# Rebalancing engine work and PSUM transpose banks, with the first gate projection moved ahead of the paired projections, in a hybrid MLA and differential attention layer

A Trainium2 kernel in Tile, reviewed for correctness before it was run.

## The reference

~~~python
import math
import jax, jax.numpy as jnp
from jax import lax
import numpy as np
D_MODEL = 1024
BATCH = 1
SEQ = 1024
DEPTH = 1
ROPE_THETA = 500000.0
Q_BLOCK = 128
NORM_EPS = 1e-6
SUBLN_EPS = 1e-5
MLA_HEADS = 4
MLA_NOPE = 128
MLA_ROPE = 64
MLA_V = 128
KV_RANK = 128
MLA_WIDTH = MLA_HEADS * MLA_V
DIFF_HEADS = 4
DIFF_QK = 64
DIFF_V = 2 * DIFF_QK
DIFF_ROPE = DIFF_QK // 4
DIFF_WIDTH = DIFF_HEADS * DIFF_V
MIX_WIDTH = MLA_WIDTH + DIFF_WIDTH
PROJ_SIZES = (
    MLA_HEADS * MLA_NOPE,
    MLA_HEADS * MLA_ROPE,
    KV_RANK,
    MLA_ROPE,
    MLA_WIDTH,
    DIFF_HEADS * 2 * DIFF_QK,
    DIFF_HEADS * 2 * DIFF_QK,
    DIFF_WIDTH,
    DIFF_WIDTH,
)
PROJ_OUT = sum(PROJ_SIZES)
PROJ_SPLITS = tuple(int(s) for s in np.cumsum(PROJ_SIZES)[:-1])
kernel_name = "hybrid_mla_diffattn_parallel_heads"
def rmsnorm(x, g, eps=NORM_EPS):
    xf = x.astype(jnp.float32)
    y = xf * lax.rsqrt(jnp.mean(xf * xf, axis=-1, keepdims=True) + eps)
    return (y * g.astype(jnp.float32)).astype(x.dtype)
def rope_tables(seq, dim):
    inv_freq = ROPE_THETA ** (-jnp.arange(0, dim, 2, dtype=jnp.float32) / dim)
    ang = jnp.arange(seq, dtype=jnp.float32)[:, None] * inv_freq[None, :]
    return jnp.cos(ang), jnp.sin(ang)
def apply_rope(x, cos, sin):
    half = cos.shape[-1]
    shp = (1, x.shape[1]) + (1,) * (x.ndim - 3) + (half,)
    c = cos.reshape(shp).astype(x.dtype)
    s = sin.reshape(shp).astype(x.dtype)
    x1 = x[..., :half]
    x2 = x[..., half:2 * half]
    rot = jnp.concatenate([x1 * c - x2 * s, x2 * c + x1 * s], axis=-1)
    return jnp.concatenate([rot, x[..., 2 * half:]], axis=-1)
def causal_attention(q, k, v, scale):
    B, S, H, Dk = q.shape
    Dv = v.shape[-1]
    nb = S // Q_BLOCK
    qb = q.reshape(B, nb, Q_BLOCK, H, Dk).transpose(1, 0, 2, 3, 4)
    kpos = jnp.arange(S)
    def one_block(args):
        qi, i = args
        s = jnp.einsum('bqhd,bkhd->bhqk', qi, k).astype(jnp.float32) * scale
        qpos = i * Q_BLOCK + jnp.arange(Q_BLOCK)
        mask = kpos[None, :] <= qpos[:, None]
        s = jnp.where(mask[None, None], s, -jnp.inf)
        p = jax.nn.softmax(s, axis=-1).astype(v.dtype)
        return jnp.einsum('bhqk,bkhd->bqhd', p, v)
    out = lax.map(one_block, (qb, jnp.arange(nb)))
    return out.transpose(1, 0, 2, 3, 4).reshape(B, S, H, Dv)
def setup_inputs(seed: int = 0) -> dict:
    key = jax.random.key(seed)
    ks = jax.random.split(key, 14)
    nrm = jax.random.normal
    f32 = jnp.float32
    return {
        "x": nrm(ks[0], (BATCH, SEQ, D_MODEL), f32),
        "ln_pre_g": 1.0 + 0.02 * nrm(ks[1], (DEPTH, D_MODEL), f32),
        "w_in": nrm(ks[2], (DEPTH, D_MODEL, PROJ_OUT), f32) * D_MODEL ** -0.5,
        "kv_norm_g": 1.0 + 0.02 * nrm(ks[3], (DEPTH, KV_RANK), f32),
        "w_uk": nrm(ks[4], (DEPTH, KV_RANK, MLA_HEADS * MLA_NOPE), f32) * KV_RANK ** -0.5,
        "w_uv": nrm(ks[5], (DEPTH, KV_RANK, MLA_HEADS * MLA_V), f32) * KV_RANK ** -0.5,
        "lambda_q1": 0.1 * nrm(ks[6], (DEPTH, DIFF_QK), f32),
        "lambda_k1": 0.1 * nrm(ks[7], (DEPTH, DIFF_QK), f32),
        "lambda_q2": 0.1 * nrm(ks[8], (DEPTH, DIFF_QK), f32),
        "lambda_k2": 0.1 * nrm(ks[9], (DEPTH, DIFF_QK), f32),
        "subln_g": 1.0 + 0.02 * nrm(ks[10], (DEPTH, DIFF_V), f32),
        "w_out": nrm(ks[11], (DEPTH, MIX_WIDTH, D_MODEL), f32) * MIX_WIDTH ** -0.5,
        "ln_post_g": 1.0 + 0.02 * nrm(ks[12], (DEPTH, D_MODEL), f32),
    }
def reference(x, ln_pre_g, w_in, kv_norm_g, w_uk, w_uv, lambda_q1, lambda_k1,
              lambda_q2, lambda_k2, subln_g, w_out, ln_post_g):
    B, S, _ = x.shape
    cos_a, sin_a = rope_tables(S, MLA_ROPE)
    cos_b, sin_b = rope_tables(S, DIFF_ROPE)
    mla_scale = 1.0 / math.sqrt(MLA_NOPE + MLA_ROPE)
    diff_scale = 1.0 / math.sqrt(DIFF_QK)
    for l in range(DEPTH):
        lambda_init = 0.8 - 0.6 * math.exp(-0.3 * l)
        h = rmsnorm(x, ln_pre_g[l])
        proj = h @ w_in[l]
        (q_nope, q_rope, c_kv, k_rope, g_a,
         dq, dk, dv, g_b) = jnp.split(proj, PROJ_SPLITS, axis=-1)
        q_nope = q_nope.reshape(B, S, MLA_HEADS, MLA_NOPE)
        q_rope = apply_rope(q_rope.reshape(B, S, MLA_HEADS, MLA_ROPE), cos_a, sin_a)
        c_kv = rmsnorm(c_kv, kv_norm_g[l])
        k_nope = (c_kv @ w_uk[l]).reshape(B, S, MLA_HEADS, MLA_NOPE)
        v_a = (c_kv @ w_uv[l]).reshape(B, S, MLA_HEADS, MLA_V)
        k_rope = apply_rope(k_rope[:, :, None, :], cos_a, sin_a)
        k_rope = jnp.broadcast_to(k_rope, (B, S, MLA_HEADS, MLA_ROPE))
        q_a = jnp.concatenate([q_nope, q_rope], axis=-1)
        k_a = jnp.concatenate([k_nope, k_rope], axis=-1)
        o_a = causal_attention(q_a, k_a, v_a, mla_scale).reshape(B, S, MLA_WIDTH)
        o_a = o_a * jax.nn.silu(g_a)
        dq = apply_rope(dq.reshape(B, S, DIFF_HEADS, 2, DIFF_QK), cos_b, sin_b)
        dk = apply_rope(dk.reshape(B, S, DIFF_HEADS, 2, DIFF_QK), cos_b, sin_b)
        dv = dv.reshape(B, S, DIFF_HEADS, DIFF_V)
        lam = (jnp.exp(jnp.sum(lambda_q1[l].astype(jnp.float32) * lambda_k1[l].astype(jnp.float32)))
               - jnp.exp(jnp.sum(lambda_q2[l].astype(jnp.float32) * lambda_k2[l].astype(jnp.float32)))
               + lambda_init)
        a1 = causal_attention(dq[..., 0, :], dk[..., 0, :], dv, diff_scale)
        a2 = causal_attention(dq[..., 1, :], dk[..., 1, :], dv, diff_scale)
        o_b = a1 - lam.astype(a1.dtype) * a2
        o_b = rmsnorm(o_b, subln_g[l], SUBLN_EPS) * (1.0 - lambda_init)
        o_b = o_b.reshape(B, S, DIFF_WIDTH) * jax.nn.silu(g_b)
        mixed = jnp.concatenate([o_a, o_b], axis=-1) @ w_out[l]
        x = x + rmsnorm(mixed, ln_post_g[l])
    return x
_drawn_inputs = setup_inputs
def setup_inputs(seed=0):
    import zlib
    import numpy as np
    out = dict(_drawn_inputs(seed))
    spreads = {}
    factors = {'kv_norm_g': 23.955,
     'lambda_q1': 109.512,
     'lambda_k2': 90.168,
     'subln_g': 20.304,
     'ln_post_g': 35.163,
     'lambda_k1': 3.475}
    for name, (base, spread) in spreads.items():
        noise = np.random.default_rng([zlib.crc32(name.encode()), seed]).standard_normal(out[name].shape)
        drawn = base * np.exp(spread * noise) if base else spread * noise
        out[name] = __import__('jax').numpy.asarray(drawn.astype(out[name].dtype))
    for name, factor in factors.items():
        out[name] = (out[name] * factor).astype(out[name].dtype)
    return out
~~~

## The kernel before

This version passed the check below.

Parts that the change does not touch are left out, as marked.

~~~python
from contextlib import ExitStack
import concourse.bass as bass
import concourse.tile as tile
from concourse import mybir
from concourse._compat import with_exitstack
from concourse.masks import make_identity
F32 = mybir.dt.float32
F32R = mybir.dt.float32r
BF16 = mybir.dt.bfloat16
AF = mybir.ActivationFunctionType
ALU = mybir.AluOpType
PSUM = bass.MemoryType.PSUM
DRAM = bass.MemoryType.DRAM
P = 128
T = 1024
KT = 8
H = 4
NB = T // P
SC_A = 192.0 ** -0.5
SC_B = 64.0 ** -0.5
LAM0 = 0.2
NEG = -1e30
MASK_A = [(i + 16) % 32 for i in range(32)]
MASK_B = [(i + 8) % 16 if i < 16 else i for i in range(32)]
class Slots:
    def __init__(self, pool, n, prefix, w=T):
        self.pool, self.free, self.prefix, self.n, self.w = pool, list(range(n)), prefix, 0, w
    def room(self, n):
        return len(self.free) >= n
    def get(self, name, dtype=F32R):
        i = self.free.pop(0)
        self.n += 1
        t = self.pool.tile([P, self.w], dtype, tag=f"{self.prefix}{i}", name=f"{name}_{self.n}")
        return t, i
    def put(self, *tiles):
        for t in tiles:
            self.free.append(t[1])
@with_exitstack
def hybrid_layer_kernel(
    ctx: ExitStack,
    tc: tile.TileContext,
    xT: bass.AP,
    x: bass.AP,
    w0: bass.AP,
    wt: bass.AP,
    wukv: bass.AP,
    wout: bass.AP,
# ... lines 48 to 53 left out
):
    nc = tc.nc
    const = ctx.enter_context(tc.tile_pool(name="const", bufs=1))
    xp = ctx.enter_context(tc.tile_pool(name="xp", bufs=1))
    hinp = ctx.enter_context(tc.tile_pool(name="hinp", bufs=1))
    wp = ctx.enter_context(tc.tile_pool(name="wp", bufs=3))
    pp = ctx.enter_context(tc.tile_pool(name="pp", bufs=1))
    ptp = ctx.enter_context(tc.tile_pool(name="ptp", bufs=1))
    tp = ctx.enter_context(tc.tile_pool(name="tp", bufs=2))
    gp = ctx.enter_context(tc.tile_pool(name="gp", bufs=1))
    nar = ctx.enter_context(tc.tile_pool(name="nar", bufs=4))
    psj = ctx.enter_context(tc.tile_pool(name="psj", bufs=2, space=PSUM))
    pss = ctx.enter_context(tc.tile_pool(name="pss", bufs=2, space=PSUM))
    pst = ctx.enter_context(tc.tile_pool(name="pst", bufs=2, space=PSUM))
    pso = ctx.enter_context(tc.tile_pool(name="pso", bufs=2, space=PSUM))
    drp = ctx.enter_context(tc.tile_pool(name="drp", bufs=1, space=DRAM))
    hin = Slots(hinp, 15, "h")
    prs = Slots(pp, 5, "p")
    g5 = Slots(gp, 5, "g", 512)
    ident = const.tile([P, P], F32, name="ident")
    make_identity(nc, ident)
    sel = const.tile([P, P], F32, name="sel")
    nc.vector.tensor_reduce(
        sel[:, 0:32], ident.rearrange("p (d i) -> p i d", d=4), axis=mybir.AxisListType.X, op=ALU.add
    )
    for d in range(1, 4):
        nc.vector.tensor_copy(sel[:, 32 * d : 32 * d + 32], sel[:, 0:32])
    quad = const.tile([P, 4], F32, name="quad")
    nc.vector.tensor_reduce(quad, ident.rearrange("p (a i) -> p a i", i=32), axis=mybir.AxisListType.X, op=ALU.add)
    nc.vector.tensor_scalar(quad, quad, P * 1e-5, None, ALU.mult)
    nhalf = const.tile([P, 1], F32, name="nhalf")
    nc.vector.memset(nhalf, -0.5)
    first = nar.tile([P, 4], F32, tag="st", name="first", bufs=6)[:, 0:1]
    nc.scalar.activation(first, nhalf, AF.Exp)
    sml = const.tile([P, 10], F32, name="sml")
    def pow_nhalf(o, i, n):
        nc.gpsimd.tensor_tensor(o, i, nhalf.broadcast_to([P, n]), op=ALU.pow)
    def split(hi, lo, src, eng=None):
        nc.scalar.copy(hi, src)
        (eng or nc.vector).tensor_tensor(lo, src, hi.bitcast(F32), op=ALU.subtract)
    xh = [xp.tile([P, T], F32R, tag=f"xh{k}", name=f"xh{k}") for k in range(KT)]
    xl = [xp.tile([P, T], F32R, tag=f"xl{k}", name=f"xl{k}") for k in range(KT)]
    def load_w(src):
        w = src.shape[-1]
        raw = wp.tile([P, 512], F32, tag="wr", name="wr", bufs=2)
# ... lines 99 to 101 left out
    def split_w(raw, w=512, eng=None):
        wh = wp.tile([P, 512], F32R, tag="wh", name="wh")
        wl = wp.tile([P, 512], F32R, tag="wl", name="wl")
        nc.scalar.copy(wh[:, :w], raw[:, :w])
        (eng or nc.gpsimd).tensor_tensor(wl[:, :w], raw[:, :w], wh[:, :w].bitcast(F32), op=ALU.subtract)
        return wh, wl
    acc = [
        [pss.tile([P, 512], F32, tag="s", name="s") for _ in range(2)],
        [pso.tile([P, 512], F32, tag="o", name="o") for _ in range(2)],
        [psj.tile([P, 512], F32, tag="j", name="j") for _ in range(2)],
    ]
    ssq = const.tile([P, NB], F32, name="ssq")
    mask = const.tile([P, 512], BF16, name="mask")
    nc.vector.memset(mask, 0.0)
    warm = pst.tile([P, 512], F32, tag="t", name="warm")
    for i in range(WARM):
        nc.tensor.matmul(warm, mask[:, 0:P], mask, start=True, stop=True)
    tri = tp.tile([P, P], F32, tag="e", name="tri")
    lam = tp.tile([P, 256], F32, tag="e", name="lam")
    x_loads, w_slots = [], [hin.get("wf", F32) for _ in range(KT // 2)]
    korder = [k + 4 * i for k in range(KT // 2) for i in range(2)]
    def load_k(i):
        k = korder[i]
        xr = prs.get("xr", F32)
        raw = w_slots[i // 2][0][:, (i % 2) * 512 : (i % 2) * 512 + 384]
        if i == 0:
            nc.sync.dma_start(xr[0][:, 0:512], xT[0:P, 0:512])
            nc.sync.dma_start(sml, smalls)
            nc.sync.dma_start(raw, w0[k])
            x_loads.append(nc.sync.dma_start(xr[0][:, 512:T], xT[0:P, 512:T]).ins)
        else:
            nc.sync.dma_start(raw, w0[k])
            x_loads.append(nc.sync.dma_start(xr[0], xT[k * P : (k + 1) * P, :]).ins)
        return xr, raw
    def square_x(j):
        slot = hin.get("xn", F32)
        xn = slot[0]
        with tc.issue_after(x_loads[min(j + XLAG, KT - 1)]):
            nc.sync.dma_start(xn, x[j * P : (j + 1) * P, :])
        nc.scalar.activation(xn, xn, AF.Square, accum_out=ssq[:, j : j + 1])
        hin.put(slot)
    tq = [[None] * 4 for _ in range(4)]
    def build_t(k, x0, x1):
# ... lines 145 to 150 left out
        for o, a, b in ((f[0], b12, b11), (f[1], b22, f[0]), (f[2], b22, b12), (f[3], b21, f[1])):
            nc.vector.tensor_tensor(o, a, b, op=ALU.subtract)
        for j in (1, 0, 2, 3):
            t = tq[j][k][0]
            nc.scalar.copy(t[:, 0:512], f[j])
            nc.gpsimd.tensor_tensor(t[:, 512:T], f[j], t[:, 0:512].bitcast(F32), op=ALU.subtract)
        g5.put(*fs)
    xrs = {}
    loaded = load_k(0)
    for i, k in enumerate(korder):
        xr, raw = loaded
        xrs[k] = xr
        if i + 1 < KT:
            loaded = load_k(i + 1)
        if i == 3:
            nc.sync.dma_start(tri, maskd)
            nc.sync.dma_start(lam, lams.partition_broadcast(P))
            nc.vector.tensor_copy(mask[:, 384:], tri)
        halves = [slice(0, 512), slice(512, T)] if i < 2 else [slice(0, T)]
        for hi, cs in enumerate(halves):
            nc.scalar.activation(xh[k][:, cs], xr[0][:, cs], AF.Copy, scale=sml[:, k : k + 1])
            if hi == 0:
                wh = wp.tile([P, 512], F32R, tag="wh", name="wh")
                wl = wp.tile([P, 512], F32R, tag="wl", name="wl")
                eng = nc.vector if i == 0 else nc.gpsimd
                nc.scalar.copy(wh[:, 0:320], raw[:, 0:320])
                eng.tensor_tensor(wl[:, 0:256], raw[:, 0:256], wh[:, 0:256].bitcast(F32), op=ALU.subtract)
                eng.tensor_tensor(wh[:, 320:384], raw[:, 320:384], wh[:, 256:320].bitcast(F32), op=ALU.subtract)
            nc.vector.tensor_scalar(xr[0][:, cs], xr[0][:, cs], sml[:, k : k + 1], None, ALU.mult)
            nc.vector.tensor_tensor(xl[k][:, cs], xr[0][:, cs], xh[k][:, cs].bitcast(F32), op=ALU.subtract)
        if i % 2:
            hin.put(w_slots[i // 2])
        if i >= XLAG:
            square_x(i - XLAG)
        for n in range(2):
            for pi, (a, b) in enumerate(((wh, xh[k]), (wl, xh[k]), (wh, xl[k]))):
                for m in range(3):
                    if m == 2 and pi == 1:
                        continue
                    nc.tensor.matmul(
                        acc[m][n], a[:, m * P : (m + 1) * P], b[:, n * 512 : (n + 1) * 512],
                        start=(i == 0 and pi == 0), stop=(i == KT - 1 and pi == 2),
                    )
        if i == KT - 1:
            for j in range(KT - XLAG, KT):
                square_x(j)
        if i % 2:
            build_t(k - 4, xrs[k - 4][0], xr[0])
            prs.put(xrs[k - 4], xr)
    ld = const.tile([P, 2], F32, name="ld")
    lj = tp.tile([P, 64], F32, tag="sw", name="lj", bufs=1)
    for i in range(2):
        nc.vector.tensor_tensor_reduce(
            lj, lam[:, i * 128 : i * 128 + 64], lam[:, i * 128 + 64 : i * 128 + 128],
            1.0, 0.0, ALU.mult, ALU.add, ld[:, i : i + 1],
        )
    le = const.tile([P, 2], F32, name="le")
    nc.scalar.activation(le, ld, AF.Exp)
    nlam = const.tile([P, 1], F32, name="nlam")
    nc.vector.scalar_tensor_tensor(nlam, le[:, 1:2], -LAM0, le[:, 0:1], op0=ALU.add, op1=ALU.subtract)
    gsub = const.tile([P, 1], F32, name="gsub")
    nc.vector.tensor_scalar(gsub, sml[:, 9:10], 0.5 * (1.0 - LAM0), None, ALU.mult)
    ms = ssq
    nc.vector.tensor_scalar(ms, ssq, 1.0 / T, 1e-6, ALU.mult, ALU.add)
    rstd = const.tile([P, NB], F32, name="rstd")
    pow_nhalf(rstd, ms, NB)
    R = const.tile([P, T], F32, name="R")
    def make_r(n):
        pt = pst.tile([P, 512], F32, tag="t", name="t")
        for j in range(4):
            nc.tensor.transpose(
                pt[:, j * P : (j + 1) * P], rstd[:, 4 * n + j : 4 * n + j + 1].broadcast_to([P, P]), ident
            )
        nc.vector.tensor_copy(R[:, n * 512 : (n + 1) * 512], pt)
    def load_tables(which):
        cr = const.tile([P, T], F32, tag="cr", name=f"cr{which}")
        sr = const.tile([P, T], F32, tag="sr", name=f"sr{which}")
        nc.sync.dma_start(cr, tabs[2 * which])
        nc.sync.dma_start(sr, tabs[2 * which + 1])
        return cr, sr
    def scale_tables(t, n, eng):
        cs = slice(n * 512, (n + 1) * 512)
        nc.vector.tensor_tensor(t[0][:, cs], t[0][:, cs], R[:, cs], op=ALU.mult)
        eng.tensor_tensor(t[1][:, cs], t[1][:, cs], R[:, cs], op=ALU.mult)
    state = {}
    spill = {}
    def store(key, n, *parts):
        if key not in spill:
            spill[key] = [drp.tile([P, T], F32, tag=f"{key}{i}", name=f"sp_{key[0]}{i}") for i in range(len(parts))]
        for d, t in zip(spill[key], parts):
            nc.sync.dma_start(d[:, n * 512 : (n + 1) * 512], t if t.dtype == F32 else t.bitcast(F32))
    def split_store(key, n, e, eng):
        xt = tp.tile([P, 512], F32R, tag="th", name="xt")
        zt = tp.tile([P, 512], F32R, tag="tl", name="zt")
        split(xt, zt, e, eng)
        store(key, n, xt, zt)
    def ev_rot(src, n, key, let):
        cs = slice(n * 512, (n + 1) * 512)
        sw = tp.tile([P, 512], F32, tag="sw", name="sw", bufs=1)
        e = tp.tile([P, 512], F32, tag="e", name="e")
        nc.vector.stream_shuffle(sw, src, MASK_A if key[0] in ("kr", "qr") else MASK_B)
        nc.vector.tensor_tensor(e, src, tab[0][:, cs], op=ALU.mult)
        let()
        nc.gpsimd.tensor_tensor(sw, sw, tab[1][:, cs], op=ALU.mult)
        nc.vector.tensor_tensor(e, e, sw, op=ALU.add)
        split_store(key, n, e, nc.vector)
        yield
    def ev_kr(ps, n):
        t = g5.get("krt", F32)
        nc.scalar.copy(t[0][0:64, :], ps[64:P, :])
        nc.scalar.copy(t[0][64:P, :], ps[0:64, :])
        nc.vector.tensor_tensor(t[0], t[0], ps, op=ALU.add)
        yield from ev_rot(t[0], n, ("kr", 0), lambda: g5.put(t))
    def ev_g(ps, n, key, let=None):
        cs = slice(n * 512, (n + 1) * 512)
        e = tp.tile([P, 512], F32, tag="e", name="e")
        nc.vector.tensor_tensor(e, ps, R[:, cs], op=ALU.mult)
        th = tp.tile([P, 512], F32, tag="sw", name="sw", bufs=1)
        nc.scalar.activation(th, e, AF.Tanh, scale=0.5)
        g = tp.tile([P, 512], F32, tag="th", name="g")
        nc.vector.scalar_tensor_tensor(g, th, 1.0, e, op0=ALU.add, op1=ALU.mult)
        store(key, n, g)
        yield
    def transposes(pt, e):
        for j in range(4):
            nc.tensor.transpose(pt[:, j * P : (j + 1) * P], e[:, j * P : (j + 1) * P], ident)
    def ev_c(ps, n):
        slot = g5.get("ce", F32)
        e = slot[0]
        nc.scalar.copy(e, ps)
        yield
        pt = pst.tile([P, 512], F32, tag="t", name="t")
        transposes(pt, e)
        rs = rstd[:, 4 * n : 4 * n + 4]
        cc = nar.tile([P, 8], F32, tag="c1", name="c1", bufs=1)
        c1, c2 = cc[:, 0:4], cc[:, 4:8]
        sq = tp.tile([P, 512], F32, tag="sw", name="sqc", bufs=1)
        for j in range(4):
            nc.scalar.activation(
                sq[:, j * P : (j + 1) * P], pt[:, j * P : (j + 1) * P], AF.Square, accum_out=c1[:, j : j + 1]
            )
        nc.vector.tensor_tensor(c2, rs, rs, op=ALU.mult)
        nc.vector.scalar_tensor_tensor(c1, c1, 1.0 / P, c2, op0=ALU.mult, op1=ALU.mult)
        nc.vector.tensor_scalar(c1, c1, 1e-6, None, ALU.add)
        rc = c2
        pow_nhalf(rc, c1, 4)
        nc.vector.tensor_tensor(rc, rc, rs, op=ALU.mult)
        for j in range(4):
            nc.vector.tensor_scalar(
                e[:, j * P : (j + 1) * P], pt[:, j * P : (j + 1) * P], rc[:, j : j + 1], None, ALU.mult
            )
        split_store(("cn", 0), n, e, nc.gpsimd)
        yield
        yield
        pt = pst.tile([P, 512], F32, tag="t", name="t")
        transposes(pt, e)
        g5.put(slot)
        xt = tp.tile([P, 512], F32R, tag="th", name="xt")
        zt = tp.tile([P, 512], F32R, tag="tl", name="zt")
        nc.scalar.activation(xt, pt, AF.Copy, scale=sml[:, 8:9])
        nc.vector.scalar_tensor_tensor(
            zt, pt, sml[:, 8:9], xt.bitcast(F32), op0=ALU.mult, op1=ALU.subtract
        )
        store(("cT", 0), n, xt, zt)
    def load_uk():
        raw = load_w(wukv[:, 0:512])
        u = [ptp.tile([P, 512], F32R, tag=tag, name="uk") for tag in ("ph0", "pl0")]
        nc.scalar.copy(u[0], raw)
        nc.gpsimd.tensor_tensor(u[1], raw, u[0].bitcast(F32), op=ALU.subtract)
        state["uk"] = u
    def ev_qn(src, n, key, let):
        cs = slice(n * 512, (n + 1) * 512)
        h = key[1]
        qh = tp.tile([P, 512], F32R, tag="th", name="qh")
        ql = tp.tile([P, 512], F32R, tag="tl", name="ql")
        split(qh, ql, src)
        let()
        yield
        pa = pst.tile([P, 512], F32, tag="t", name="t")
        us = slice(h * P, (h + 1) * P)
        for i, (a, b) in enumerate(((0, qh), (1, qh), (0, ql))):
            nc.tensor.matmul(pa, state["uk"][a][:, us], b, start=(i == 0), stop=(i == 2))
        e = tp.tile([P, 512], F32, tag="e", name="e")
        nc.vector.tensor_tensor(e, pa, R[:, cs], op=ALU.mult)
        split_store(key, n, e, nc.vector)
    def ev_dv(src, n, key, let):
        cs = slice(n * 512, (n + 1) * 512)
        slot = g5.get("dve", F32)
        nc.vector.tensor_tensor(slot[0], src, R[:, cs], op=ALU.mult)
        let()
        yield
        pt = pst.tile([P, 512], F32, tag="t", name="t")
        transposes(pt, slot[0])
        g5.put(slot)
        split_store(key, n, pt, nc.vector)
    ev = {"qr": ev_rot, "dk": ev_rot, "dq": ev_rot, "dv": ev_dv, "qn": ev_qn}
    ready = set()
    done = set()
    scratch = drp.tile([2 * H, P, T], F32, name="scratch")
    MM = 0.2135
    def filler():
        t0 = 2 * len(PAIRS)
        raws = [load_w(wt[t0, g]) for g in range(2)]
        for ti, key in enumerate(GATES):
            ws = [split_w(r) for r in raws]
            if ti + 1 < len(GATES):
                raws = [load_w(wt[t0 + ti + 1, g]) for g in range(2)]
            for n in range(2):
                ps = psj.tile([P, 512], F32, tag="j", name="j")
                for k in range(KT):
                    wh, wl = ws[k // 4]
                    c = slice((k % 4) * P, (k % 4 + 1) * P)
                    for pi, (a, b) in enumerate(((wh, xh[k]), (wh, xl[k]), (wl, xh[k]))):
                        nc.tensor.matmul(
                            ps, a[:, c], b[:, n * 512 : (n + 1) * 512],
                            start=(k == 0 and pi == 0), stop=(k == KT - 1 and pi == 2),
                        )
                    if k % 2 == 1 and k < KT - 1:
                        yield 6 * MM
                for _ in ev_g(ps, n, key):
                    pass
                ready.add((*key, n))
                yield 6 * MM
        gpb = const.tile([P, T], F32, tag="cr", name="gpb")
        nc.sync.dma_start(gpb, gpost.partition_broadcast(P))
        order = [*range(H, 2 * H), *range(H)]
        wo = {}
        for i, k in enumerate(order):
            wo[k] = (
                xp.tile([P, T], F32R, tag=f"xh{i}", name=f"woh{k}"),
                xp.tile([P, T], F32R, tag=f"xl{i}", name=f"wol{k}"),
            )
        for i in range(2 * KT):
            n, k = divmod(i, KT)
            k = order[k]
            cs = slice(n * 512, (n + 1) * 512)
            tag = ("wr", "wh", "wl", "wh", "wl", "wr", "wh", "wl")[i % 8]
            wr = wp.tile([P, 512], F32, tag=tag, name="wor", bufs=2 if tag == "wr" else 3)
            nc.sync.dma_start(wr, wout[k * P : (k + 1) * P, cs])
            nc.scalar.copy(wo[k][0][:, cs], wr)
            nc.gpsimd.tensor_tensor(wo[k][1][:, cs], wr, wo[k][0][:, cs].bitcast(F32), op=ALU.subtract)
        yield 0.01
        def can_prep(j):
            return j < NB and j not in parts and (H - 2, j // 2) in done and hin.room(2)
        def prep(j):
            mh, ml = hin.get("mh"), hin.get("ml")
            for g in (1, 0):
                nh = H if g else H - 1
                cs = slice(g * 512, g * 512 + nh * P)
                mr = tp.tile([P, 512], F32, tag="e", name="mr")[:, : nh * P]
                nc.sync.dma_start(
                    mr.rearrange("p (h t) -> p h t", h=nh),
                    scratch[H * g : H * g + nh, :, j * P : (j + 1) * P].rearrange("h p t -> p h t"),
                )
                nc.scalar.copy(mh[0][:, cs], mr)
                nc.vector.tensor_tensor(ml[0][:, cs], mr, mh[0][:, cs].bitcast(F32), op=ALU.subtract)
            parts[j] = mh, ml
        parts = {}
        for j in range(NB):
# ... lines 410 to 421 left out
            y = [wp.tile([P, 512], F32, tag=tag, name="y") for tag in ("wh", "wl")]
            pieces = [(0, 512), (512, T)] if j < NB - 1 else [(0, 512), (512, 768), (768, T)]
            xn = []
            for n in range(2):
                xn.append(tp.tile([P, 512], F32, tag="th", name="xn"))
                nc.sync.dma_start(xn[n], x[j * P : (j + 1) * P, n * 512 : (n + 1) * 512])
            q2, qs, qi = None, nar.tile([P, 8], F32, tag="q", name="q", bufs=2), 0
            for lo, hi in pieces:
                cs, w = slice(lo, hi), hi - lo
                ps = psj.tile([P, 512], F32, tag="j", name="j")
# ... lines 432 to 447 left out
                sq = tp.tile([P, 512], F32, tag="tl", name="sq")
# ... lines 449 to 466 left out
            if j % 4 == 3:
                hin.put(state["m3", j // 4])
            yield 6 * MM
        while True:
            yield None
# ... lines 472 to 490 left out
    def drain(room=5):
        while pend and (room == 5 or not g5.room(room)):
            step()
    raw_t = {}
    def load_pair(i):
        if i < len(PAIRS):
            raw_t[i] = [prs.get("wr", F32) for _ in range(2)]
            for m in range(2):
                for g in range(2):
                    nc.sync.dma_start(raw_t[i][m][0][:, g * 512 : (g + 1) * 512], wt[2 * i + m, g])
    def operands():
        def add(a, b, op, pool, tag, **kw):
            t = pool.tile([P, 512], F32, tag=tag, name="ws", **kw)
            nc.vector.tensor_tensor(t, a, b, op=op)
            return t
        for i in range(len(PAIRS)):
            (a11, a12), (a21, a22) = ((t[0][:, 0:512], t[0][:, 512:T]) for t in raw_t[i])
            yield split_w(a11)
            s1 = add(a21, a22, ALU.add, wp, "wr", bufs=2)
            s2 = add(s1, a11, ALU.subtract, ptp, "ph1")
            yield split_w(s2)
            yield split_w(s1)
            yield split_w(a12)
            s3 = add(a11, a21, ALU.subtract, wp, "wr", bufs=2)
            yield split_w(s3)
            s4 = add(a12, s2, ALU.subtract, ptp, "pl1")
            yield split_w(s4)
            yield split_w(a22)
            prs.put(*raw_t[i])
            load_pair(i + 2)
    ops, wq = operands(), []
    def fetch():
        w = next(ops, None)
        if w is not None:
            wq.append(w)
    def quarter(r, c):
        return [(xh[4 * r + k][:, c * 512 : (c + 1) * 512], xl[4 * r + k][:, c * 512 : (c + 1) * 512]) for k in range(4)]
    def tpart(j):
        return [(t[0][:, 0:512], t[0][:, 512:T]) for t in tq[j]]
    def product(ps, b, start=False):
        fetch()
        wh, wl = wq.pop(0)
        for k, (bh, bl) in enumerate(b):
            c = slice(k * P, (k + 1) * P)
            for pi, (u, v) in enumerate(((wh, bh), (wh, bl), (wl, bh))):
                nc.tensor.matmul(
                    ps, u[:, c], v, start=(start and k == 0 and pi == 0), stop=(k == 3 and pi == 2),
                    skip_group_check=not start,
                )
            if k % 2:
                step()
    def evict(key, n, src, slot=None):
        drain()
        gen = ev[key[0]](src, n, key, lambda: slot and g5.put(slot))
        next(gen)
        pend.append(gen)
    def pair(i):
        k0, k1 = PAIRS[i]
        a = pss.tile([P, 512], F32, tag="s", name="s")
        b = pso.tile([P, 512], F32, tag="o", name="o")
        c = psj.tile([P, 512], F32, tag="j", name="j")
        def total(out, ps, add):
            drain(1)
            nc.vector.tensor_tensor(out[0], ps, add[0], op=ALU.add)
        product(a, quarter(0, 0), True)
        drain(1)
# ... lines 557 to 571 left out
        product(c, quarter(1, 1))
        total(m16, c, m16)
        evict(k0, 1, m16[0], m16)
        product(b, tpart(3))
        total(m1, b, m1)
        evict(k1, 0, m1[0], m1)
    load_pair(0)
    load_pair(1)
    load_uk()
    fetch()
    for n in range(2):
        make_r(n)
    for n in range(2):
        scale_tables(tab, n, nc.gpsimd)
    gc0 = ev_c(acc[0][0], 0)
    next(gc0)
    for _ in ev_g(acc[1][0], 0, ("gb", 0)):
        pass
    for _ in ev_kr(acc[2][0], 0):
        pass
    pend += [gc0, ev_g(acc[1][1], 1, ("gb", 0)), ev_kr(acc[2][1], 1), ev_c(acc[0][1], 1)]
    for i in range(len(PAIRS)):
        pair(i)
        if i == 1:
            drain()
            tab = load_tables(1)
            for n in range(2):
                scale_tables(tab, n, nc.gpsimd)
    drain()
    ready.update((("gb", 0, n) for n in range(2)))
    for j in (1, 0, 2, 3):
        for t in tq[j]:
            t[2].put(t)
    loaded = set()
    loads = [("dk", 0), ("dq", 0), ("dv", 0)]
    loads += [(k, h) for h in range(1, H) for k in ("dk", "dq", "dv")]
    loads += [("cT", 0), ("kr", 0), ("qa", 0), ("qs", 0), ("cn", 0), ("uv", 0)]
    loads += [(k, h) for h in range(1, H) for k in ("qa", "qs")]
    gates = [(k, h, n) for k in ("gb", "ga") for h in range(H) for n in range(2)]
    SIZE = {"dk": 4, "qs": 1, "uv": 1}
    def load_in(kind, h):
        def move(slot, rows, key, part, rows2):
            nc.sync.dma_start(slot[0][rows, :].bitcast(F32), spill[key][part][rows2, :])
        half = [slice(0, 64), slice(64, P)]
        if kind == "dk":
            state["dk", h] = [[hin.get("dkh"), hin.get("dkl")] for _ in range(2)]
# ... lines 618 to 630 left out
        elif kind == "uv":
            state["uv"] = hin.get("uv")
            u = state["uv"][0]
            raw = load_w(wukv[:, 512:T])
            nc.scalar.activation(u[:, 0:512], raw, AF.Copy, scale=sml[:, 8:9])
            nc.vector.scalar_tensor_tensor(
                u[:, 512:T], raw, sml[:, 8:9], u[:, 0:512].bitcast(F32), op0=ALU.mult, op1=ALU.subtract
            )
        else:
# ... lines 640 to 664 left out
    def stage1(hd, p):
        maps, _, _, scale = heads(hd)
        out_ = []
        ls = nar.tile([P, 2 * len(maps)], F32, tag="ls", name="ls", bufs=3)
        for qb in (2 * p, 2 * p + 1):
            n = (qb + 1) * P
            pts = []
            for mi, passes in enumerate(maps):
                slot = prs.get("pr", F32)
                pr = slot[0]
                st = nar.tile([P, 4], F32, tag="st", name="st", bufs=6)
                mx = None
                for c0, w in chunks(n):
                    wm = max(256, w)
                    s = pss.tile([P, 512], F32, tag="s", name="s")
                    for pi, (a, b) in enumerate(passes):
                        nc.tensor.matmul(
                            s[:, :wm], a[:, qb * P : (qb + 1) * P], b[:, c0 : c0 + wm],
                            start=(pi == 0), stop=(pi == len(passes) - 1),
                        )
                    m_ = mask[:, 512 - w :] if c0 + w == n else mask[:, 0:1].broadcast_to([P, w])
                    mx2 = st[:, 0:1] if c0 == 0 else st[:, 1:2]
                    nc.vector.tensor_tensor_reduce(
                        pr[:, c0 : c0 + w], s[:, :w], m_, -scale, 3e38 if mx is None else mx, ALU.add, ALU.min, mx2
                    )
                    mx = mx2
                    if c0 + w < n:
                        yield len(passes) * wm / 512 * MM
                l = ls[:, 2 * mi + qb % 2 : 2 * mi + qb % 2 + 1]
                nc.scalar.activation(pr[:, :n], pr[:, :n], AF.Exp, bias=mx, scale=-1.0, accum_out=l)
                pts.append(slot)
                if mi == 0 and len(maps) == 1:
                    rl = st[:, 2:3]
                    nc.vector.reciprocal(rl, l)
                    nc.scalar.activation(pr[:, :n], pr[:, :n], AF.Copy, scale=rl)
                elif mi == 0:
                    nl = st[:, 2:3]
                    nc.vector.tensor_scalar(nl, l, nlam, None, ALU.mult)
                else:
                    cf = st[:, 3:4]
                    nc.vector.reciprocal(cf, l)
                    nc.vector.tensor_scalar(cf, cf, nl, None, ALU.mult)
                    p1 = pts[0][0]
                    if qb % 2:
                        nc.vector.scalar_tensor_tensor(
                            p1[:, :n], pr[:, :n], cf, p1[:, :n], op0=ALU.mult, op1=ALU.add
                        )
                    else:
                        nc.scalar.activation(pr[:, :n], pr[:, :n], AF.Copy, scale=cf)
                        nc.gpsimd.tensor_tensor(p1[:, :n], p1[:, :n], pr[:, :n], op=ALU.add)
                    prs.put(slot)
                yield len(passes) * wm / 512 * MM
            out_.append(pts[0])
        if len(maps) == 2:
            nc.scalar.activation(ls[:, 0:2], ls[:, 0:2], AF.Square)
        probs[hd, p] = *out_, ls
    def stage2(hd, p):
        pa, pb, ls = probs[hd, p]
        _, vh, vl, _ = heads(hd)
        o = pso.tile([P, 512], F32, tag="o", name="o")
        vf = ptp.tile([P, P], F32, tag="vf", name="vf", bufs=1)
        ks = slice((2 * p + 1) * P, (2 * p + 2) * P)
        nc.gpsimd.tensor_tensor(vf, vh[:, ks].bitcast(F32), vl[:, ks].bitcast(F32), op=ALU.add)
        def trans(g):
            last = g == p
            pt = pst.tile([P, 512], F32, tag="t", name="t")
            blocks = [(pa, 2 * g), (pb, 2 * g), (pb, 2 * g + 1)] if last else [
                (pa, 2 * g), (pb, 2 * g), (pa, 2 * g + 1), (pb, 2 * g + 1)
            ]
            ph = ptp.tile([P, 512], F32R, tag=f"ph{ngr[0] % 2}", name="ph")
            pl = ptp.tile([P, 512], F32R, tag=f"pl{ngr[0] % 2}", name="pl")
            ngr[0] += 1
            for i, b in enumerate(blocks):
                nc.tensor.transpose(pt[:, i * P : (i + 1) * P], b[0][0][:, b[1] * P : (b[1] + 1) * P], ident)
            w = 256 if last else 512
            split(ph[:, :w], pl[:, :w], pt[:, :w])
            if not last:
                return ph, pl, None
            pf = ptp.tile([P, P], F32, tag="pf", name="pf", bufs=1)
            nc.scalar.copy(pf, pt[:, 256:384])
            return ph, pl, pf
        def pv(g, ph, pl, pf):
            for i in range(1 if pf is not None else 2):
                ks = slice((2 * g + i) * P, (2 * g + i + 1) * P)
                for pi, (a, b) in enumerate(((vh, ph), (vl, ph), (vh, pl))):
                    nc.tensor.matmul(
                        o[:, 0:256], a[:, ks], b[:, i * 256 : (i + 1) * 256],
                        start=(g == 0 and i == 0 and pi == 0), stop=False,
                    )
            if pf is not None:
                nc.tensor.matmul(o[:, P:256], vf, pf, start=False, stop=True)
        prev = None
        for g in range(p + 1):
            t = trans(g)
            if g == p:
                prs.put(pa, pb)
            yield 2 * MM
            if prev is not None:
                pv(g - 1, *prev)
                yield 3 * MM
            prev = t
        pv(p, *prev)
        gate = state[("ga", hd) if hd < H else ("gb", hd - H), p // 2]
        gen = (finish_a(hd, p, o, gate) if hd < H else finish_b(hd - H, p, o, gate, ls))
        og = next(gen)
# ... lines 770 to 773 left out
    def fin_tiles(dtype=F32):
        i = nfin[0] % 2 * 256
        nfin[0] += 1
        t = gp.tile([P, 512], dtype, tag=f"g{sms[1]}", name="fin")
# ... lines 778 to 794 left out
    def finish_b(h, p, o, g, ls):
# ... lines 796 to 801 left out
        fn = nar.tile([P, 8], F32, tag="fn", name="fn", bufs=1)
# ... lines 803 to 808 left out
        ss = nar.tile([P, 8], F32, tag="ss", name="ss", bufs=2)
# ... lines 810 to 813 left out
        r8 = nar.tile([P, 8], F32, tag="r8", name="r8", bufs=2)
# ... lines 815 to 895 left out
    after1(*items[0])
    for i, (hd, p) in enumerate(items):
        rate = RATES[i // 4]
        if not require(*inputs2(hd, p)):
            raise RuntimeError("no room")
        nxt = items[i + 1] if i + 1 < len(items) else None
        early = nxt is not None and require(*inputs1(nxt[0]))
        gens, costs = [stage2(hd, p)], [cost2(hd, p)]
        if early:
            gens.append(stage1(*nxt))
            costs.append(cost1(*nxt))
        merge(gens, costs, rate)
        if early:
            after1(*nxt)
        after2(hd, p)
        if nxt is not None and not early:
            if not require(*inputs1(nxt[0])):
                raise RuntimeError("no room")
            merge([stage1(*nxt)], [cost1(*nxt)], 5.0)
            after1(*nxt)
    while later:
        run_later()
        pump(4.0)
    while pump(1.0) is not None:
        pass
FIRST = ("c", "gb", "kr")
PAIRS = (
    (("qr", 0), ("qn", 0)), (("qr", 1), ("qn", 1)), (("qn", 2), ("qn", 3)),
    (("dk", 0), ("dv", 0)), (("dq", 0), ("dv", 1)), (("dk", 1), ("dv", 2)), (("dq", 1), ("dv", 3)),
    (("dk", 2), ("dq", 2)), (("dk", 3), ("dq", 3)),
)
GATES = tuple(("gb", h) for h in range(1, H)) + tuple(("ga", h) for h in range(H))
ORDER = [t for pair in PAIRS for t in pair] + list(GATES)
RATES = (0.6, 0.6, 0.6, 0.6, 0.3, 0.3, 0.3, 3.0)
AHEAD = 5.0
LEAD = 3.5
BRIDGE = 11.0
WARM = 7
XLAG = 2
_INS = ["xT", "x", "w0", "wt", "wukv", "wout", "smalls", "lams", "gpost", "tabs", "mask"]
_OUTS = [((1024, 1024), "float32")]
def _tables(np):
    def table(dim):
# ... lines 939 to 956 left out
def _layout(np, inputs):
# ... lines 958 to 960 left out
    off = np.concatenate([[0], np.cumsum((512, 256, 128, 64, 512, 512, 512, 512, 512))])
    qn, qr, c, kr, ga, dq, dk, dv, gb = off[:9]
    perm = np.concatenate([np.arange(0, 16), np.arange(32, 48), np.arange(16, 32), np.arange(48, 64)])
    ar = np.arange(P)
# ... lines 965 to 991 left out
def kernel(**inputs):
# ... lines 993 to 1000 left out
    for name in _INS:
        a = _np.ascontiguousarray(laid[name])
        arrays[f"in_{name}_dram"] = a
        args.append(nc.dram_tensor(f"in_{name}_dram", a.shape, _mybir.dt.from_np(a.dtype), kind="ExternalInput").ap())
    for i, (shape, dtype) in enumerate(_OUTS):
        dt = _mybir.dt.from_np(_np.dtype(dtype))
        args.append(nc.dram_tensor(f"out_{i}_dram", shape, dt, kind="ExternalOutput").ap())
# ... lines 1008 to 1013 left out
~~~

## The change

The change keeps TensorE busy while the input norm statistics settle. The first deferred gate projection runs in two spare PSUM banks around `make_r`, and it leaves the later filler. The transpose pool becomes two named single-buffer banks, so that the code decides which bank each use takes. Several elementwise steps move from VectorE to ScalarE or GpSimd, the low part of the scaled input is formed in one fused instruction, and the filler pacing constants are retuned for one gate less.

~~~diff
--- before.py
+++ after.py
@@ -63,11 +63,17 @@
     gp = ctx.enter_context(tc.tile_pool(name="gp", bufs=1))
     nar = ctx.enter_context(tc.tile_pool(name="nar", bufs=4))
     psj = ctx.enter_context(tc.tile_pool(name="psj", bufs=2, space=PSUM))
     pss = ctx.enter_context(tc.tile_pool(name="pss", bufs=2, space=PSUM))
-    pst = ctx.enter_context(tc.tile_pool(name="pst", bufs=2, space=PSUM))
+    pst = ctx.enter_context(tc.tile_pool(name="pst", bufs=1, space=PSUM))
     pso = ctx.enter_context(tc.tile_pool(name="pso", bufs=2, space=PSUM))
     drp = ctx.enter_context(tc.tile_pool(name="drp", bufs=1, space=DRAM))
+    turn = [0]
+    def pst_tile(i=None):
+        if i is None:
+            turn[0] += 1
+            i = turn[0] % 2
+        return pst.tile([P, 512], F32, tag=f"t{i}", name="t")
     hin = Slots(hinp, 15, "h")
     prs = Slots(pp, 5, "p")
     g5 = Slots(gp, 5, "g", 512)
     ident = const.tile([P, P], F32, name="ident")
@@ -112,9 +118,9 @@
     ]
     ssq = const.tile([P, NB], F32, name="ssq")
     mask = const.tile([P, 512], BF16, name="mask")
     nc.vector.memset(mask, 0.0)
-    warm = pst.tile([P, 512], F32, tag="t", name="warm")
+    warm = pst_tile(0)
     for i in range(WARM):
         nc.tensor.matmul(warm, mask[:, 0:P], mask, start=True, stop=True)
     tri = tp.tile([P, P], F32, tag="e", name="tri")
     lam = tp.tile([P, 256], F32, tag="e", name="lam")
@@ -175,10 +181,13 @@
                 eng = nc.vector if i == 0 else nc.gpsimd
                 nc.scalar.copy(wh[:, 0:320], raw[:, 0:320])
                 eng.tensor_tensor(wl[:, 0:256], raw[:, 0:256], wh[:, 0:256].bitcast(F32), op=ALU.subtract)
                 eng.tensor_tensor(wh[:, 320:384], raw[:, 320:384], wh[:, 256:320].bitcast(F32), op=ALU.subtract)
-            nc.vector.tensor_scalar(xr[0][:, cs], xr[0][:, cs], sml[:, k : k + 1], None, ALU.mult)
-            nc.vector.tensor_tensor(xl[k][:, cs], xr[0][:, cs], xh[k][:, cs].bitcast(F32), op=ALU.subtract)
+            nc.vector.scalar_tensor_tensor(
+                xl[k][:, cs], xr[0][:, cs], sml[:, k : k + 1], xh[k][:, cs].bitcast(F32),
+                op0=ALU.mult, op1=ALU.subtract,
+            )
+        nc.scalar.activation(xr[0], xr[0], AF.Copy, scale=sml[:, k : k + 1])
         if i % 2:
             hin.put(w_slots[i // 2])
         if i >= XLAG:
             square_x(i - XLAG)
@@ -215,9 +224,9 @@
     rstd = const.tile([P, NB], F32, name="rstd")
     pow_nhalf(rstd, ms, NB)
     R = const.tile([P, T], F32, name="R")
     def make_r(n):
-        pt = pst.tile([P, 512], F32, tag="t", name="t")
+        pt = pst_tile(1)
         for j in range(4):
             nc.tensor.transpose(
                 pt[:, j * P : (j + 1) * P], rstd[:, 4 * n + j : 4 * n + j + 1].broadcast_to([P, P]), ident
             )
@@ -251,9 +260,9 @@
         nc.vector.stream_shuffle(sw, src, MASK_A if key[0] in ("kr", "qr") else MASK_B)
         nc.vector.tensor_tensor(e, src, tab[0][:, cs], op=ALU.mult)
         let()
         nc.gpsimd.tensor_tensor(sw, sw, tab[1][:, cs], op=ALU.mult)
-        nc.vector.tensor_tensor(e, e, sw, op=ALU.add)
+        nc.gpsimd.tensor_tensor(e, e, sw, op=ALU.add)
         split_store(key, n, e, nc.vector)
         yield
     def ev_kr(ps, n):
         t = g5.get("krt", F32)
@@ -278,9 +287,9 @@
         slot = g5.get("ce", F32)
         e = slot[0]
         nc.scalar.copy(e, ps)
         yield
-        pt = pst.tile([P, 512], F32, tag="t", name="t")
+        pt = pst_tile()
         transposes(pt, e)
         rs = rstd[:, 4 * n : 4 * n + 4]
         cc = nar.tile([P, 8], F32, tag="c1", name="c1", bufs=1)
         c1, c2 = cc[:, 0:4], cc[:, 4:8]
@@ -301,9 +310,9 @@
             )
         split_store(("cn", 0), n, e, nc.gpsimd)
         yield
         yield
-        pt = pst.tile([P, 512], F32, tag="t", name="t")
+        pt = pst_tile()
         transposes(pt, e)
         g5.put(slot)
         xt = tp.tile([P, 512], F32R, tag="th", name="xt")
         zt = tp.tile([P, 512], F32R, tag="tl", name="zt")
@@ -325,9 +334,9 @@
         ql = tp.tile([P, 512], F32R, tag="tl", name="ql")
         split(qh, ql, src)
         let()
         yield
-        pa = pst.tile([P, 512], F32, tag="t", name="t")
+        pa = pst_tile()
         us = slice(h * P, (h + 1) * P)
         for i, (a, b) in enumerate(((0, qh), (1, qh), (0, ql))):
             nc.tensor.matmul(pa, state["uk"][a][:, us], b, start=(i == 0), stop=(i == 2))
         e = tp.tile([P, 512], F32, tag="e", name="e")
@@ -338,36 +347,39 @@
         slot = g5.get("dve", F32)
         nc.vector.tensor_tensor(slot[0], src, R[:, cs], op=ALU.mult)
         let()
         yield
-        pt = pst.tile([P, 512], F32, tag="t", name="t")
+        pt = pst_tile()
         transposes(pt, slot[0])
         g5.put(slot)
         split_store(key, n, pt, nc.vector)
     ev = {"qr": ev_rot, "dk": ev_rot, "dq": ev_rot, "dv": ev_dv, "qn": ev_qn}
     ready = set()
     done = set()
     scratch = drp.tile([2 * H, P, T], F32, name="scratch")
     MM = 0.2135
+    def conv(ps, ws, n):
+        for k in range(KT):
+            wh, wl = ws[k // 4]
+            c = slice((k % 4) * P, (k % 4 + 1) * P)
+            for pi, (a, b) in enumerate(((wh, xh[k]), (wh, xl[k]), (wl, xh[k]))):
+                nc.tensor.matmul(
+                    ps, a[:, c], b[:, n * 512 : (n + 1) * 512],
+                    start=(k == 0 and pi == 0), stop=(k == KT - 1 and pi == 2),
+                )
+            if k % 2 == 1 and k < KT - 1:
+                yield
     def filler():
-        t0 = 2 * len(PAIRS)
+        t0 = 2 * len(PAIRS) + 1
         raws = [load_w(wt[t0, g]) for g in range(2)]
-        for ti, key in enumerate(GATES):
+        for ti, key in enumerate(GATES[1:]):
             ws = [split_w(r) for r in raws]
-            if ti + 1 < len(GATES):
+            if ti + 2 < len(GATES):
                 raws = [load_w(wt[t0 + ti + 1, g]) for g in range(2)]
             for n in range(2):
                 ps = psj.tile([P, 512], F32, tag="j", name="j")
-                for k in range(KT):
-                    wh, wl = ws[k // 4]
-                    c = slice((k % 4) * P, (k % 4 + 1) * P)
-                    for pi, (a, b) in enumerate(((wh, xh[k]), (wh, xl[k]), (wl, xh[k]))):
-                        nc.tensor.matmul(
-                            ps, a[:, c], b[:, n * 512 : (n + 1) * 512],
-                            start=(k == 0 and pi == 0), stop=(k == KT - 1 and pi == 2),
-                        )
-                    if k % 2 == 1 and k < KT - 1:
-                        yield 6 * MM
+                for _ in conv(ps, ws, n):
+                    yield 6 * MM
                 for _ in ev_g(ps, n, key):
                     pass
                 ready.add((*key, n))
                 yield 6 * MM
@@ -498,11 +510,11 @@
             for m in range(2):
                 for g in range(2):
                     nc.sync.dma_start(raw_t[i][m][0][:, g * 512 : (g + 1) * 512], wt[2 * i + m, g])
     def operands():
-        def add(a, b, op, pool, tag, **kw):
+        def add(a, b, op, pool, tag, eng=None, **kw):
             t = pool.tile([P, 512], F32, tag=tag, name="ws", **kw)
-            nc.vector.tensor_tensor(t, a, b, op=op)
+            (eng or nc.vector).tensor_tensor(t, a, b, op=op)
             return t
         for i in range(len(PAIRS)):
             (a11, a12), (a21, a22) = ((t[0][:, 0:512], t[0][:, 512:T]) for t in raw_t[i])
             yield split_w(a11)
@@ -510,9 +522,9 @@
             s2 = add(s1, a11, ALU.subtract, ptp, "ph1")
             yield split_w(s2)
             yield split_w(s1)
             yield split_w(a12)
-            s3 = add(a11, a21, ALU.subtract, wp, "wr", bufs=2)
+            s3 = add(a11, a21, ALU.subtract, wp, "wr", nc.gpsimd, bufs=2)
             yield split_w(s3)
             s4 = add(a12, s2, ALU.subtract, ptp, "pl1")
             yield split_w(s4)
             yield split_w(a22)
@@ -574,22 +586,32 @@
         evict(k0, 1, m16[0], m16)
         product(b, tpart(3))
         total(m1, b, m1)
         evict(k1, 0, m1[0], m1)
+    ws = [split_w(load_w(wt[2 * len(PAIRS), g])) for g in range(2)]
     load_pair(0)
     load_pair(1)
+    bridge = [pst_tile(0)]
+    for _ in conv(bridge[0], ws, 0):
+        pass
+    for n in range(2):
+        make_r(n)
+    bridge.append(pst_tile(1))
+    for _ in conv(bridge[1], ws, 1):
+        pass
     load_uk()
     fetch()
-    for n in range(2):
-        make_r(n)
     for n in range(2):
         scale_tables(tab, n, nc.gpsimd)
     gc0 = ev_c(acc[0][0], 0)
     next(gc0)
     for _ in ev_g(acc[1][0], 0, ("gb", 0)):
         pass
     for _ in ev_kr(acc[2][0], 0):
         pass
+    for n in range(2):
+        for _ in ev_g(bridge[n], n, GATES[0]):
+            pass
     pend += [gc0, ev_g(acc[1][1], 1, ("gb", 0)), ev_kr(acc[2][1], 1), ev_c(acc[0][1], 1)]
     for i in range(len(PAIRS)):
         pair(i)
         if i == 1:
@@ -597,9 +619,9 @@
             tab = load_tables(1)
             for n in range(2):
                 scale_tables(tab, n, nc.gpsimd)
     drain()
-    ready.update((("gb", 0, n) for n in range(2)))
+    ready.update(((*k, n) for k in (("gb", 0), GATES[0]) for n in range(2)))
     for j in (1, 0, 2, 3):
         for t in tq[j]:
             t[2].put(t)
     loaded = set()
@@ -698,13 +720,13 @@
                     nc.vector.reciprocal(rl, l)
                     nc.scalar.activation(pr[:, :n], pr[:, :n], AF.Copy, scale=rl)
                 elif mi == 0:
                     nl = st[:, 2:3]
-                    nc.vector.tensor_scalar(nl, l, nlam, None, ALU.mult)
+                    nc.scalar.activation(nl, l, AF.Copy, scale=nlam)
                 else:
                     cf = st[:, 3:4]
                     nc.vector.reciprocal(cf, l)
-                    nc.vector.tensor_scalar(cf, cf, nl, None, ALU.mult)
+                    nc.scalar.activation(cf, cf, AF.Copy, scale=nl)
                     p1 = pts[0][0]
                     if qb % 2:
                         nc.vector.scalar_tensor_tensor(
                             p1[:, :n], pr[:, :n], cf, p1[:, :n], op0=ALU.mult, op1=ALU.add
@@ -726,9 +748,9 @@
         ks = slice((2 * p + 1) * P, (2 * p + 2) * P)
         nc.gpsimd.tensor_tensor(vf, vh[:, ks].bitcast(F32), vl[:, ks].bitcast(F32), op=ALU.add)
         def trans(g):
             last = g == p
-            pt = pst.tile([P, 512], F32, tag="t", name="t")
+            pt = pst_tile()
             blocks = [(pa, 2 * g), (pb, 2 * g), (pb, 2 * g + 1)] if last else [
                 (pa, 2 * g), (pb, 2 * g), (pa, 2 * g + 1), (pb, 2 * g + 1)
             ]
             ph = ptp.tile([P, 512], F32R, tag=f"ph{ngr[0] % 2}", name="ph")
@@ -925,12 +947,12 @@
     (("dk", 2), ("dq", 2)), (("dk", 3), ("dq", 3)),
 )
 GATES = tuple(("gb", h) for h in range(1, H)) + tuple(("ga", h) for h in range(H))
 ORDER = [t for pair in PAIRS for t in pair] + list(GATES)
-RATES = (0.6, 0.6, 0.6, 0.6, 0.3, 0.3, 0.3, 3.0)
+RATES = (0.75, 0.75, 0.75, 0.75, 0.1, 0.1, 0.1, 3.0)
 AHEAD = 5.0
 LEAD = 3.5
-BRIDGE = 11.0
+BRIDGE = 6.0
 WARM = 7
 XLAG = 2
 _INS = ["xT", "x", "w0", "wt", "wukv", "wout", "smalls", "lams", "gpost", "tabs", "mask"]
 _OUTS = [((1024, 1024), "float32")]
~~~

## The check

The check is the build for the chip, then a run in the instruction-level simulator with its race detector on. The run must end, and the outputs must be finite and agree with the reference within bounds. The ways it can end:

A. it passes
B. a data race: two accesses to the same memory (SBUF, PSUM or DRAM) that nothing orders, a PSUM bank conflict among them
C. a semaphore race: a wait that different increments can meet, or an increment or clear that is not ordered with a wait and can change what the wait sees
D. deadlock or hang: instructions wait on each other for ever, whether the build finds the cycle, the simulator stops, or the run times out
E. NaN or inf turns up in an output or on the way
F. wrong values: finite, but they differ from the reference by more than the check allows
G. a read of memory that was never written or still holds another tile's data, or an access out of bounds
H. the build refuses the kernel: no space, an operand or instruction that the hardware rules do not allow, or a check of the builder such as low-precision accumulation
I. the chip stops the program with an error

## The review, before the run

**PSUM transpose banks.** The pool goes from one tag with `bufs=2` to `t0` and `t1` with `bufs=1`. The total is unchanged: psj 2, pss 2, pso 2, pst 2, which is 8 banks. One slot per tag is stricter, because a tile still waiting for a later reader would block the next tile of its tag.

The start-up order is as follows:
- `warm` takes t0 and has only matmul writers.
- `bridge[0]` takes t0 after it.
- `make_r(0)` and `make_r(1)` both take t1, and each ends in `nc.vector.tensor_copy(R[...], pt)`.
- `bridge[1]` then takes t1.

No `pst_tile()` is traced between the bridge allocations and `ev_g(bridge[n], n, GATES[0])`. `next(gc0)` stops at the first `yield`, before its transpose tile. `load_uk`, `fetch`, `scale_tables`, `ev_g` and `ev_kr` take no pst tile. The first rotating use has `turn` 1, hence t1, and `bridge[1]` already has its reader. In `ev_c`, `ev_qn`, `ev_dv` and `trans`, every tile is consumed before the next yield. Program order is therefore feasible with one slot per tag, and no cycle appears.

**Accumulation groups.** Each bridge group is 24 matmuls alone in its bank, with start at k=0, pi=0 and stop at k=7, pi=2. The transposes of `make_r` use t1 while t0 holds the first group, so no zero region is shared.

**Weight buffers.** `ws` holds two of three `wh`/`wl` slots. The next `fetch` takes the third, and the one after reuses a slot whose last reader in `conv` is already traced. `wr` has two slots: two bridge loads, then `load_uk`, each released by its split. Four of the five `prs` slots are free before `load_pair(0)` and `load_pair(1)` take those four.

**Gate bookkeeping.** `ORDER` puts `GATES[0]` at `wt[2 * len(PAIRS)]`, which is the index the bridge loads. The filler starts at `2 * len(PAIRS) + 1` over `GATES[1:]`, six trips. The preload test `ti + 2 < len(GATES)` is true for ti 0 to 4 and loads the next index each time. `("gb", 1, 0)` and `("gb", 1, 1)` enter `ready` after both stores are traced. `conv` keeps the three intermediate yields per half.

**Input split.** `xl` is now `xr * g - xh` in one VectorE instruction from unscaled `xr`. ScalarE then scales `xr` in place, after both halves and before `build_t`. Tile orders that write after the `xh` and `xl` reads, and `build_t` still receives scaled data. There is no double scaling, because the old in-place VectorE multiply is gone. The same instruction with an F32R output is already used for `zt`.

**Engine moves.** `e` and `sw` in `ev_rot` are SBUF tiles, and so are `a11`, `a21` and `s3`, so GpSimd touches no PSUM. The new `eng` parameter of `add` is positional only for `s3`; the other calls pass `bufs` by keyword or nothing.

`nl` and `cf` become ScalarE copies with a [P, 1] scale, a form the kernel already uses with `rl`. `l` is a ScalarE accumulator output read by the next ScalarE instruction. The Trainium skill's page on VectorE performance modes warns that such a read is stale without a semaphore. Tile tracks this dependency, and the existing `AF.Square` on `ls` already relies on it. `l` is read before that square overwrites it.

**Pacing.** This deserves the least trust, because `require`, `merge` and part of `filler` are not shown. Each gate costs 16 * 3 * MM, about 10.2 µs, so the filler needs 61.5 µs instead of 71.7. Taking a head at roughly 20 µs, the differential heads now supply about 6 + 60 µs against 11 + 48 before. Gates are ready relatively sooner despite the later rate of 0.1. `prep` remains guarded by `done` and `hin.room(2)`, so earlier arrival should not exhaust `hin`. A "no room" error remains possible but unlikely.

**Numerics.** Products are the same fp32 products on another engine, and the bridge uses the filler's own three-pass scheme.

A 0.81, B 0.02, C 0.01, D 0.05, E 0.01, F 0.03, G 0.02, H 0.04, I 0.01

Forecast: A

## The result

The version passed the check. It also gave the right result on a Trainium2 chip.

## Which parts matter

Each of these was run through the same check:

- the change without its part at lines 360 to 514 (from `for k in range(KT):`) of the kernel before: passed the check

## Why

The version passed the check and also gave the right result on a Trainium2 chip. The reasons below come from reading the code. No run tests them one by one, apart from the single part-out run.

**Transpose banks at start-up.** This is the riskiest place, because `pst` now has one slot per tag. In code order:
- `warm` takes t0 and has only matmul writers.
- `bridge[0]` takes t0 and is filled by `conv`.
- Both `make_r` calls take t1 through `pt = pst_tile(1)`, and each tile is freed by `nc.vector.tensor_copy(R[:, n * 512 : (n + 1) * 512], pt)`.
- Only then does `bridge.append(pst_tile(1))` take t1.
- The readers of both bridge banks, `ev_g(bridge[n], n, GATES[0])`, come later and need `R`.

No step waits on something placed after it. Had `bridge[1]` been allocated and filled before `make_r`, it would hold t1. The transposes of `make_r` would wait for that bank. Its release needs `ev_g`, which reads the `R` that `make_r` has yet to write. That cycle is a deadlock (not run).

**Rotating use afterwards.** `next(gc0)` stops at the `yield` after `nc.scalar.copy(e, ps)`, before `ev_c` takes a bank. The first `pst_tile()` therefore comes after both bridge readers are traced. From then on each user (`ev_c`, `ev_qn`, `ev_dv`, `trans`) traces its last read of the bank before it yields or returns. Holding a bank across a yield would let another generator, if it were advanced in between, ask for the same tag ahead of the holder's reader (not run).

**Accumulation.** Each bridge group opens with `start=(k == 0 and pi == 0)`, is alone in its bank and closes before the next use. By the Trainium skill's page on PSUM, a start clears written-bits over the whole 2 KiB bank in the quadrants it writes. Transposes sent to t0 after `bridge[0]` would still not have damaged its partial sum, because the bank belongs to one tile at a time. They would have waited for the reader of `bridge[0]`, which needs `R`, and that is the same cycle as above (not run).

**Input split.** `xl` is formed from unscaled `xr` with `op0=ALU.mult, op1=ALU.subtract`. The in-place scaling `nc.scalar.activation(xr[0], xr[0], AF.Copy, scale=sml[:, k : k + 1])` stands after the loop over halves and before `build_t`. Tile keeps the overwrite behind those reads. Inside that loop, on the trips with two halves, it would have scaled the second half before `xh` and `xl` read it, giving a double scale (not run).

**Gate bookkeeping.** The bridge uses `wt[2 * len(PAIRS), g]`. The filler starts one tile later with `GATES[1:]`, six trips, and `ti + 2 < len(GATES)` preloads on trips 0 to 4. Keeping the old `ti + 1` test would have indexed `wt` one tile past its end, on trip 5 (not run). `ready` gains `GATES[0]` for both halves, so its consumers can find it.

**Engine moves.** `e`, `sw`, `a11`, `a21` and `s3` are SBUF tiles, so GpSimd stays off PSUM. `nl` and `cf` use a `[P, 1]` scale on ScalarE, as the line with `scale=rl` already did.

**The part-out run.** The change without its part at lines 360 to 514 also passed. By position, that part holds the filler's inner loop and the `s3` move to GpSimd. Neither is needed for the pass.

**Not settled.** The evidence does not separate the contributions of `RATES` and `BRIDGE`. Parts of `filler` and the code that paces them are not printed. The pass shows that these values raise no "no room" error, not how much slack they leave. The size of the numerical margin is also not shown.

## On a chip

The skill's VectorE page reports stale reads on silicon between two instructions of one engine with no semaphore between them, among them a ScalarE accumulator output used as the next instruction's `scale`. Here `l` is an accumulator output read as the data input of the next ScalarE instruction in code order. The kernel leaves the wait to Tile, and the generated waits are not printed. The stated result closes this as far as one chip run with right output can. Speed on the chip is not shown.

## The review in hindsight

The forecast was right. The deciding step was listing, in code order, who takes t0 and t1 and seeing that `bridge[1]` takes t1 only after both `make_r` tiles have their reader, followed by the remark that "`next(gc0)` stops at the first `yield`". The count of six filler trips and the test `ti + 2 < len(GATES)` closed the indexing risk.

Two steps were weaker. The pacing paragraph rests on "Taking a head at roughly 20 µs", a figure that no printed line supports, so its 66 against 59 comparison carries little. The pass shows that no "no room" error came, not that the estimate was correct.

"Products are the same fp32 products on another engine" was stated without being worked out. The multiply and subtract for `xl` became one fused instruction, and `build_t` now receives a product formed on ScalarE. `xl` is still the scaled input minus `xh`, and `build_t` still receives scaled data, so the conclusion likely stands.

## What to carry to other kernels

When a rotating pool is replaced by single-buffer tags, list each tag's takers in code order and check that every holder's last reader can run without a later taker of that tag. When work moves ahead of a value it will need, such as a row scale, check that its buffer is not one that value's producer has yet to use. When one item leaves a loop for an earlier place, recount the trips, the preload test and the ready set.
